# A change to a kernel

A Trainium2 kernel in raw Bass. Each change is traced through the code before it is run; then its result is given, and at the end why.

## The inputs

From the reference program:

~~~python
D_MODEL = 1024
BATCH = 1
SEQ = 256
DEPTH = 2
D_MIX = D_MODEL
HG_HEADS = 4
HG_DK = 128
HG_DV = 128
HG_W = HG_HEADS * HG_DV
HG_CHUNK = 64
NSA_HEADS = 8
NSA_KV_HEADS = 2
NSA_DH = 64
NSA_G = NSA_HEADS // NSA_KV_HEADS
NSA_W = NSA_HEADS * NSA_DH
KV_W = NSA_KV_HEADS * NSA_DH
CMP_BLOCK = 32
CMP_STRIDE = 16
CMP_HIDDEN = 128
SLC_BLOCK = 64
SLC_TOPK = 16
SLC_Q_BLOCK = 64
WINDOW = 512
Q_BLOCK = 128
FORCE_SCORE = 1e4
ROPE_THETA = 500000.0
ROPE_DIM = NSA_DH // 4
PLE_DIM = 256
RMS_EPS = 1e-6
IN_SPLITS = (HG_W,) * 5 + (NSA_W,) + (KV_W,) * 6 + (3 * NSA_HEADS, NSA_W)
IN_COLS = 5 * HG_W + NSA_W + 6 * KV_W + 3 * NSA_HEADS + NSA_W
N_EVEN = (DEPTH + 1) // 2
N_ODD = DEPTH // 2
LRU_WIDTH = D_MODEL // 2
LRU_HEADS = 8
LRU_HEAD_DIM = LRU_WIDTH // LRU_HEADS
LRU_CONV = 4
LRU_C = 8.0
LRU_MIN_RAD = 0.9
LRU_MAX_RAD = 0.999
SC_WIDTH = D_MODEL // 2
SC_CONV = 3
EVEN_IN = 2 * LRU_WIDTH + 3 * SC_WIDTH
SGU_WIDTH = D_MODEL // 2
SGU_HEADS = 8
CHUNK = 128
FOX_HEADS = 8
def setup_inputs(seed=0):
    out = dict(first_inputs(seed))
    for name, value in second_inputs(seed + 1).items():
        if name != "x":
            out[name + "_2"] = value
    return out
def setup_inputs(seed=0):
    import zlib
    import numpy as np
    out = dict(_drawn_inputs(seed))
    spreads = {}
    factors = {'hgrn_onorm_g': 4.602,
     'nsa_qnorm_g': 8.0,
     'nsa_knorm_g': 8.0,
     'cmp_pe': 4.902,
     'ple_norm_g': 5.378,
     'lru_ba_2': 8.0,
     'lru_bx_2': 5.257,
     'sgu_norm_2': 5.59,
     'fox_bf_2': 4.945,
     'sgu_b_2': 2.892}
    for name, (base, spread) in spreads.items():
        noise = np.random.default_rng([zlib.crc32(name.encode()), seed]).standard_normal(out[name].shape)
        drawn = base * np.exp(spread * noise) if base else spread * noise
        out[name] = __import__('jax').numpy.asarray(drawn.astype(out[name].dtype))
    for name, factor in factors.items():
        out[name] = (out[name] * factor).astype(out[name].dtype)
    return out
~~~

## The kernel

This version passes the check below. Parts that the changes do not touch are left out, as marked.

~~~python
from contextlib import ExitStack
import numpy as np
import concourse.bass as bass
from concourse import mybir
P = 128
T = 256
NT = T // P
D = 1024
ND = D // P
DEPTH = 2
HALF = 512
NH4 = HALF // P
IN1 = 4376
PLE = 256
FF = 2816
NFF = FF // P
# ... lines 17 to 21 left out
SLOTS = 3
PANEL = 2048
# ... lines 24 to 37 left out
def const_table():
    p = np.arange(P)
    parts = [("ident", np.eye(P)), ("ones", np.ones((P, P))),
# ... lines 41 to 73 left out
NCONST = max(a + n for a, n in CONST_COLS.values())
# ... lines 75 to 83 left out
NVEC = _n
NVT = (NVEC + P - 1) // P
# ... lines 86 to 106 left out
NKH = ND // 2
# ... lines 108 to 117 left out
    def put(key, src, c0, n, split=True):
# ... lines 119 to 134 left out
LOADS, LOAD_NO, SPLIT_NO = panel_plan()
# ... lines 136 to 139 left out
SPLIT_KEYS = list(SPLIT_NO)
def build(nc, a, out):
    fills = {}
    bank_fills = [0] * 8
    with ExitStack() as ctx:
# ... lines 145 to 147 left out
        def sem(name):
            if name not in sems:
                sems[name] = ctx.enter_context(nc.semaphore(name))
            return sems[name]
        PS = ctx.enter_context(nc.psum_tensor("ps", [P, 4096], F32))
        ps = [PS[:, 512 * b:512 * (b + 1)] for b in range(8)]
        psum_full = [sem(f"psum_full{b}") for b in range(8)]
        psum_free = [sem(f"psum_free{b}") for b in range(8)]
        panel_landed = [sem(f"panel_landed{s}") for s in range(SLOTS)]
        high_ready, low_ready = sem("panel_high_ready"), sem("panel_low_ready")
        panel_free = {}
        order_of = {}
        high_from = {}
        split_from = {}
        def v3(t, n, off=0):
            w = t.shape[1] - off
            return t[:, off:off + w].rearrange("p (n w) -> p n w", n=n)
        H = sb("residual", ND * T)
        XH, XL = sb("input_high", ND * T, F32R), sb("input_low", ND * T, F32R)
        SQ = sb("squares", ND * T)
        RAW = sb("panels", SLOTS * PANEL)
        HI, LO = sb("panels_high", SLOTS * PANEL, F32R), sb("panels_low", SLOTS * PANEL, F32R)
        Y = UW = XF = SQ
        RINV = sb("rinv", T)
        CN = sb("consts", NCONST)
        LM = sb("level_masks", NBLK_LVL * BLK, I32)
        AB = sb("decay_blocks", 8 * BLK)
        VC = sb("vectors", NVT * P)
        IDB = sb("ident_bf16", P, BF16)
        NGB = sb("causal_neg_bf16", P, BF16)
# ... lines 178 to 180 left out
        SPC = sb("lru_rate", 40)
        W2 = sb("cmp_w2", 256)
        FK = sb("forget_key", 2048)
# ... lines 184 to 190 left out
        QN = sb("q_nope", 1024)
        QP = sb("query", 1024)
        U = nc.alloc_sbuf_tensor_at("unscaled", [P, 4096], F32R, offset=unscaled_at)
        assert nc.sbuf_base == unscaled_at + 4 * 4096
        QR = sb("q_rope", 1024)
        AC = sb("decay_cross", 512)
        VT = sb("values_nsa", 512)
        GT = sb("nsa_gates", 48)
# ... lines 199 to 206 stand in the diff
        VCB = sb("cmp_values", 512)
        HID = sb("cmp_hidden", 64)
        HIDV = sb("cmp_hidden_rep", P)
        KC = sb("cmp_k", 64)
# ... lines 211 to 217 left out
        raw, high_slots, low_slots = ([t[:, s * PANEL:(s + 1) * PANEL] for s in range(SLOTS)] for t in (RAW, HI, LO))
        def const(name):
            at, n = CONST_COLS[name]
            return CN[:, at:at + n]
        def vec(name, n=0, m=1):
            at = VEC_AT[name] + n
            return VC[:, at:at + m]
        h3, xf3, sq3, xh3, xl3 = (v3(t, ND) for t in (H, XF, SQ, XH, XL))
        ident = const("ident")
# ... lines 227 to 244 left out
        xt = FK[:, :].rearrange("p (n d) -> p n d", n=NT)
# ... lines 246 to 248 left out
        vrows = v3(QN, 8)
# ... lines 250 to 252 left out
        def full(eng, name):
            b, k = fills[name]
            eng.wait_ge(psum_full[b], k + 1)
        def free(name):
            return psum_free[fills[name][0]]
        def drained(eng, name):
            b, k = fills[name]
            eng.wait_ge(psum_free[b], k + 1)
        def bank(name):
            return ps[fills[name][0]]
        agenda = {l: [] for l in range(2 * DEPTH)}
        normed_last = {}
        vec_dmas = []
        for name, rows in VEC_ROWS:
# ... lines 267 to 271 left out
            while done_rows < rows:
                at = VEC_AT[name] + done_rows
                n = min(rows - done_rows, P - at % P)
                for c0 in ((0, 64) if wide64 else (0,)):
# ... lines 276 to 285 stand in the diff
        sq_ready, sq_folded = sem("squares_ready"), sem("squares_folded")
        rinv_ready = sem("rinv_ready")
        xf_ready, xh_ready = sem("normed_f32_ready"), sem("normed_high_ready")
        xn_ready = sem("normed_ready")
# ... lines 290 to 324 left out
        gains = {2 * l: ("norm_g", 8 * l) for l in range(DEPTH)}
        gains.update({2 * DEPTH: ("mix0_norm_2", 0), 2 * DEPTH + 1: ("ffn_norm_2", 0),
                      2 * DEPTH + 2: ("mix1_norm_2", 0), 2 * DEPTH + 3: ("ffn_norm_2", 8)})
        unscaled_no = {n: i for i, n in enumerate(gains)}
        uh_ready, u_ready = sem("unscaled_high_ready"), sem("unscaled_ready")
        forget_gate_ready = sem("hg_forget_sigmoid_ready")
        lru_conv_ready = sem("lru_conv_ready")
        first_taps_done, gate_taps_ready = sem("ffn_first_taps_done"), sem("ffn_last_gate_taps_ready")
# ... lines 333 to 338 stand in the diff
        @block.tensor
        def _(pe):
            last_done = [None]
            def begin(name, b):
                k = bank_fills[b]
                bank_fills[b] += 1
                fills[name] = (b, k)
                if k > 0:
                    pe.wait_ge(psum_free[b], k)
                return ps[b]
            def done(name, ins):
                order_of[name] = len(order_of)
                ins.then_inc(psum_full[fills[name][0]], 1)
                last_done[0] = name
            next_split = [SLOTS]
            def release(key):
                b, k = fills[last_done[0]]
                freed(key, (psum_full[b], k + 1), order_of[last_done[0]])
# ... lines 357 to 368 left out
            def landed(key):
                n = LOAD_NO[key]
                pe.wait_ge(panel_landed[n % SLOTS], LANDED[n])
            def split(key):
                pe.wait_ge(low_ready, SPLIT_NO[key] + 1)
            def raw_panel(key, nk=ND, n=512):
                return raw[LOAD_NO[key] % SLOTS][:, 0:nk * n].rearrange("p (k n) -> p k n", k=nk)
            def parts(key, nk=ND, n=256):
                s = SPLIT_NO[key] % SLOTS
                return [t[s][:, 0:nk * n].rearrange("p (k n) -> p k n", k=nk) for t in (high_slots, low_slots)]
            def product3(dst, w, x, start, stop, **kw):
                pe.matmul(dst, w[1], x[0], start=start, stop=False if not kw else True, **kw)
                pe.matmul(dst, w[0], x[1], start=False, stop=False if not kw else True, **kw)
                return pe.matmul(dst, w[0], x[0], start=False, stop=stop, **kw)
            def chunk(dst, w, col, mixed=None, normed=None):
                for k in range(ND):
                    if mixed is not None:
                        pe.wait_ge(y_ready, 4 * mixed + k // 2 + 1)
                    if normed is not None:
                        pe.wait_ge(xn_ready, 8 * normed + k + 1)
# ... lines 389 to 402 left out
            def two_chunks(name, b, key, mixed=None, normed=None):
                begin(name, b)
                split(key)
                for j in range(2):
                    ins = chunk(ps[b][:, j * T:(j + 1) * T], parts(key), j * P, mixed if j == 0 else None,
                                normed if j == 0 else None)
                done(name, ins)
                release(key)
            def first_two(names, b, keys, nidx, sum_bank=0, sum_at=None):
                x = [(uh[k], ul[k]) if nidx in gains else (xh3[:, k, :], xl3[:, k, :]) for k in range(ND)]
                for i in range(2):
                    if names:
                        begin(names[i], b[i])
                    split(keys[i])
                    for k in range(ND):
                        if sum_at == (i, k):
                            folded_sum(nidx, sum_bank)
                        if i == 0 and nidx in gains:
                            pe.wait_ge(u_ready, 8 * unscaled_no[nidx] + k + 1)
                        elif i == 0:
                            pe.wait_ge(xn_ready, 8 * nidx + k + 1)
                        for j in range(2):
                            ins = product3(ps[b[i]][:, j * T:(j + 1) * T],
                                           [t[:, k, j * P:(j + 1) * P] for t in parts(keys[i])],
                                           x[k], k == 0 and j == 0, True, skip_group_check=True)
                    if names:
                        done(names[i], ins)
                        release(keys[i])
                    else:
                        ins.then_inc(psum_full[b[i]], 1)
# ... lines 433 to 449 left out
            def norm_sum(nidx, b=0, quarters=range(4)):
                for g in quarters:
                    if g == 0:
                        begin(f"ms{nidx}", b)
                    pe.wait_ge(sq_ready, 4 * nidx + g + 1)
                    for c in (2 * g, 2 * g + 1):
                        ins = pe.matmul(ps[b][:, 0:T], ones, sq3[:, c, :], start=(c == 0), stop=(c == ND - 1))
                    if g == 3:
# ... lines 458 to 478 stand in the diff
                    begin(f"{tag}S{r}_{u}", b[r])
                for n in range(NT):
                    w, c = (n + 1) * P, n * P
                    for r in range(2):
# ... lines 483 to 510 left out
            def values(tag, u, pidx, vals, o, start, close=None):
# ... lines 512 to 514 left out
                for r in range(2):
                    pe.matmul(o[64 * r:64 * r + 64, :], vals(0, r), pt_lo[bb][:, r, :],
                              start=start, stop=True, skip_group_check=True)
                    ins = pe.matmul(o[64 * r:64 * r + 64, P:T], vals(1, r), pt_hi[bb][:, r, :],
                                    start=False, stop=True, skip_group_check=True)
                if close:
                    done(close, ins)
# ... lines 522 to 546 stand in the diff
                    for m in range(DEPTH):
                        begin(f"p{m}", 1 + m)
                        for k in range(2):
                            for n in range(NT):
                                ins = pe.transpose(ps[1 + m][:, k * T + n * P:k * T + (n + 1) * P],
                                                   ptok[:, m * NT + n, k * P:(k + 1) * P], ident)
                        done(f"p{m}", ins)
                def level(n, g):
                    if n == 0:
                        pe.wait_ge(hg_ready, l + 1)
                        drained(pe, f"hq{g}_{l}")
# ... lines 558 to 758 left out
                def output_rows(g, ks):
# ... lines 760 to 763 left out
                    for j in range(2):
                        for k in ks:
                            pe.wait_ge(y_ready, 4 * l + k // 2 + 1)
                            ins = product3(ps[b][:, j * T:(j + 1) * T], [t[:, k, j * P:(j + 1) * P] for t in parts(key)],
                                           (xh3[:, k, :], xl3[:, k, :]), k == 0 and j == 0, True,
                                           skip_group_check=True)
# ... lines 770 to 818 left out
            for l in range(DEPTH):
                L = DEPTH + l
                todo = noting(L)
                if l == 0:
                    def panels(*names):
                        for name, b in names:
                            for g in range(2):
                                two_chunks(f"{name}{g}", b + g, (f"{name}{g}", L),
                                           normed=nidx if (name, g) == ("ga", 0) else None)
# ... lines 828 to 841 left out
                else:
# ... lines 843 to 896 left out
                    def output_rows(g, ks):
# ... lines 898 to 901 left out
                        for j in range(2):
                            for k in ks:
                                pe.wait_ge(y_ready, 4 * L + k // 2 + 1)
                                ins = product3(ps[b][:, j * T:(j + 1) * T], [t[:, k, j * P:(j + 1) * P] for t in parts(key)],
                                               (xh3[:, k, :], xl3[:, k, :]), k == 0 and j == 0, True,
                                               skip_group_check=True)
# ... lines 908 to 953 left out
                def down(par, i, close=False, first=False):
# ... lines 955 to 962 left out
                    for g in range(4):
                        if first:
                            begin(f"down{g}_{l}", 4 + g)
                        for j in range(2):
                            c = slice((2 * g + j) * P, (2 * g + j + 1) * P)
                            for k in range(2):
                                ins = product3(ps[4 + g][:, j * T:(j + 1) * T], [w[i][:, k, c] for i in range(2)],
                                               (gh3[par][:, k, :], gl3[par][:, k, :]),
                                               first and j == 0 and k == 0, True,
                                               skip_group_check=True)
# ... lines 973 to 1008 left out
            for g in range(4):
                n, c0 = g % 2, 4 * (g // 2)
                begin(f"out{g}", 1 + g)
                for j in range(4):
                    if n == 0:
                        pe.wait_ge(xf_ready, 8 * nidx + c0 + j + 1)
# ... lines 1015 to 1017 left out
        def _(act):
# ... lines 1019 to 1023 left out
            def f(dst, src, func, **kw):
                return nc.scalar.activation(dst, src, func, **kw)
            def copy_out(name, dst, src):
                full(act, name)
                nc.scalar.copy(dst, src).then_inc(free(name), 1)
            def high_part(n, slot, size=PANEL, when=None, landed=None):
                if landed is None:
                    landed = LANDED[n]
                act.wait_ge(panel_landed[n % SLOTS], landed)
                if when is not None:
                    act.wait_ge(*when)
                nc.scalar.copy(high_slots[slot][:, 0:size], raw[n % SLOTS][:, 0:size]).then_inc(high_ready, 1)
            next_high = [0]
            def split_high(place, most=len(SPLIT_KEYS)):
                while next_high[0] < most:
                    q = next_high[0]
                    key = SPLIT_KEYS[q]
                    if q >= SLOTS and split_from.get(q, 1 << 30) > place or len(key) == 3 and \
                            key not in (("gate", key[1], 0), ("value", key[1], 0)):
                        break
                    n = LOAD_NO[key]
                    high_part(n, q % SLOTS, panel_size(n), panel_free[SPLIT_KEYS[q - SLOTS]] if q >= SLOTS else None)
                    high_from[q] = place
                    next_high[0] += 1
            def split_after(name):
                split_high(order_of[name])
            def input_high(nidx):
                for c in range(ND):
                    act.wait_ge(xf_ready, 8 * nidx + c + 1)
                    nc.scalar.copy(xh3[:, c, :], xf3[:, c, :]).then_inc(xh_ready, 1)
            def mixed_high(m, names, quarters=range(4)):
                for g in quarters:
# ... lines 1056 to 1058 left out
                        drained(act, names[g - 2])
                    nc.scalar.copy(XH[:, g * 512:(g + 1) * 512], Y[:, g * 512:(g + 1) * 512]).then_inc(yh_ready, 1)
            def log_exp():
                nc.scalar.preload_act_table_set(LOG_EXP)
            def unscaled_high(nidx, g):
# ... lines 1064 to 1079 stand in the diff
                f(RINV[:, :], bank(f"ms{nidx}")[:, 0:T], ACT.Ln, bias=EPSC[:, 0:1],
                  scale=1.0 / D).then_inc(free(f"ms{nidx}"), 1)
                drained(act, f"ms{nidx}")
                f(RINV[:, :], RINV[:, :], ACT.Exp, scale=-0.5).then_inc(rinv_ready, 1)
                if nidx < 4 * DEPTH:
                    input_high(nidx)
            def head_rinv(names, dst, width, n):
                for j, name in enumerate(names):
                    full(act, name)
                    w = n // len(names)
                    f(dst[:, j * w:(j + 1) * w], bank(name)[:, 0:w], ACT.Ln, bias=EPSC[:, 0:1],
                      scale=1.0 / width).then_inc(free(name), 1)
# ... lines 1092 to 1104 left out
                    ins.then_inc(free(name), 1)
            def turned_copies(tag, u, pidx):
                bb = pidx % 2
                copy_out(f"{tag}A{u}", pt_lo[bb].rearrange("p r t -> p (r t)"), bank(f"{tag}A{u}")[:, :])
# ... lines 1109 to 1131 stand in the diff
                    squares(nidx, lambda g: act.wait_ge(h_ready, 4 * l + g - 3), quarters=(3,))
# ... lines 1133 to 1139 stand in the diff
                    f(KQ[:, s], FG[:, s], ACT.Sigmoid, scale=-1.0)
# ... lines 1141 to 1147 stand in the diff
                    split_after(f"hi{n}_{l}")
                if l == 0:
                    for m in range(DEPTH):
                        copy_out(f"p{m}", PTR[:, m * 512:(m + 1) * 512], bank(f"p{m}")[:, :])
                log_exp()
# ... lines 1153 to 1157 left out
                for place, step, *arg in agenda[l]:
                    if step == "copy" and arg[0] in tanh_dest:
# ... lines 1160 to 1164 left out
                        f(tanh_dest[arg[0]], dest[arg[0]], ACT.Tanh, scale=0.5).then_inc(gate_tanh_ready, 1)
                    elif step == "copy":
                        name, dst = f"{arg[0]}_{l}", dest[arg[0]]
                        copy_out(name, dst, bank(name)[:, 0:dst.shape[1]])
                        if arg[0] == "nq1":
                            drained(act, name)
                            f(SQ[:, 0:1024], QN[:, :], ACT.Square).then_inc(qsq_ready, 1)
# ... lines 1172 to 1180 left out
                    elif step == "k_square":
# ... lines 1182 to 1184 left out
                        f(UK[:, 0:512], KN[:, :], ACT.Square).then_inc(ksq_ready, 1)
                    elif step == "gates":
                        for n in range(NT):
# ... lines 1188 to 1190 left out
                            f(gates[:, n, :], bank(name)[:, 2 * P:VV], ACT.Exp, scale=-1.0).then_inc(free(name), 1)
# ... lines 1192 to 1197 left out
                    elif step == "hidden":
                        full(act, f"hid_{l}")
                        f(SS[:, 0:64], bank(f"hid_{l}")[:, 0:64], ACT.Exp, scale=-1.0).then_inc(hid_exp_ready, 1)
# ... lines 1201 to 1217 left out
                    elif step == "cmp_kv":
# ... lines 1219 to 1221 left out
                        f(KC[:, 32:64], KC[:, 0:32], ACT.Square).then_inc(kcsq_ready, 1)
                    elif step == "o_square":
# ... lines 1224 to 1226 left out
                        f(SQ[:, 0:1024], QP[:, :], ACT.Square).then_inc(osq_ready, 1)
# ... lines 1228 to 1275 left out
            for l in range(DEPTH):
                if l == 0:
# ... lines 1278 to 1307 left out
                    for c in range(4):
                        ins = f(QR[:, c * T:(c + 1) * T], HZ[:, c * T:(c + 1) * T], ACT.Tanh,
                                scale=SPC[:, 4 + c:5 + c])
# ... lines 1311 to 1395 left out
                def rounds(par, i, first=False, last=False):
# ... lines 1397 to 1416 left out
                    for half in range(2):
# ... lines 1418 to 1422 left out
                        for j in range(2):
# ... lines 1424 to 1426 left out
                            ins = f(glu[par][:, c, :], src, ACT.Identity,
                                    scale=VC[:, bass.ds(m + (w0 + 2 * 2 * NFF), 1)],
# ... lines 1429 to 1456 left out
            for g in range(4):
                n, c0 = g % 2, 512 * (g // 2)
# ... lines 1459 to 1464 left out
        def _(dve):
            steps = [0]
            V = nc.vector
            def step(ins):
                steps[0] += 1
                ins.then_inc(dve_step, 1)
            def settle():
                dve.wait_ge(dve_step, steps[0])
# ... lines 1473 to 1477 left out
            def normed(nidx, gain, g0):
                dve.wait_ge(rinv_ready, nidx + 1)
                if nidx > 0:
                    full(dve, normed_last[nidx - 1])
                def chunk_low(c):
                    dve.wait_ge(xh_ready, 8 * nidx + c + 1)
                    V.tensor_tensor(xl3[:, c, :], xf3[:, c, :], xh3[:, c, :].bitcast(F32),
                                    ALU.subtract).then_inc(xn_ready, 1)
                for c in range(ND):
                    V.scalar_tensor_tensor(xf3[:, c, :], h3[:, c, :], vec(gain, g0 + c), RINV[:, :],
                                           ALU.mult, ALU.mult).then_inc(xf_ready, 1)
                    if nidx < 4 * DEPTH and c > 0:
                        chunk_low(c - 1)
                if nidx < 4 * DEPTH:
                    chunk_low(ND - 1)
            def unscaled_low(nidx, g):
                for c in (2 * g, 2 * g + 1):
                    dve.wait_ge(uh_ready, 8 * unscaled_no[nidx] + c + 1)
                    V.scalar_tensor_tensor(ul[c], h3[:, c, :], vec(gains[nidx][0], gains[nidx][1] + c),
                                           uh[c].bitcast(F32), ALU.mult, ALU.subtract).then_inc(u_ready, 1)
# ... lines 1498 to 1503 left out
            def scale_out(name, dst, factor=None):
                full(dve, name)
                scaled(dst, bank(name)[:, :], factor).then_inc(free(name), 1)
            def mixed_low(m, i):
                s = slice(i * 512, (i + 1) * 512)
                dve.wait_ge(yh_ready, 4 * m + i + 1)
                V.tensor_tensor(XL[:, s], Y[:, s], XH[:, s].bitcast(F32), ALU.subtract).then_inc(y_ready, 1)
            def low_part(n, slot, count, size=PANEL):
                dve.wait_ge(high_ready, count)
                V.tensor_tensor(low_slots[slot][:, 0:size], raw[n % SLOTS][:, 0:size], high_slots[slot][:, 0:size].bitcast(F32),
                                ALU.subtract).then_inc(low_ready, 1)
            next_low = [0]
            def split_low(place, most=len(SPLIT_KEYS)):
                while next_low[0] < most and next_low[0] in high_from and high_from[next_low[0]] <= place:
                    q = next_low[0]
                    n = LOAD_NO[SPLIT_KEYS[q]]
                    low_part(n, q % SLOTS, q + 1, panel_size(n))
                    next_low[0] += 1
            def split_after(name):
                split_low(order_of[name])
# ... lines 1524 to 1547 left out
            def fold(nidx, g):
                dve.wait_ge(sq_ready, 4 * nidx + g + 1)
                settle()
                ins = V.tensor_tensor(SQ[:, 0:512], SQ[:, 0:512], SQ[:, g * 512:(g + 1) * 512], ALU.add)
                if g == 3:
                    ins.then_inc(sq_folded, 1)
                else:
                    step(ins)
# ... lines 1556 to 1573 left out
            def add_out(prefix, suffix, nidx):
# ... lines 1575 to 1585 left out
                if prefix == "down" and nidx < 4 * DEPTH:
                    for g in range(1, 4):
                        fold(nidx, g)
            V.memset(EPSC[:, 0:1], EPS)
            V.memset(EPSC[:, 1:2], 1.0).then_inc(eps_ready, 1)
# ... lines 1591 to 1610 stand in the diff
            for l in range(DEPTH):
                V.tensor_tensor(e[:, 4 * l:4 * l + 4], lb[:, 4 * l:4 * l + 4], mx, ALU.subtract)
# ... lines 1613 to 1618 stand in the diff
            for l in range(DEPTH):
                step(V.tensor_tensor(e[:, 4 * l:4 * l + 4], e[:, 4 * l:4 * l + 4], mx, ALU.mult))
            settle()
            V.tensor_tensor(LB[:, 0:4], e[:, 0:4], e[:, 0:4], ALU.subtract)
# ... lines 1623 to 1628 stand in the diff
                link(V.reciprocal(s, s))
                link(V.tensor_tensor(s, s, z, ALU.mult))
                link(V.tensor_tensor(s2, s, s, ALU.mult))
                link(V.tensor_scalar(q, s2, 1.0 / 19, None, ALU.mult))
# ... lines 1633 to 1640 left out
            for l in range(DEPTH):
# ... lines 1642 to 1646 left out
                for g in range(2):
                    split_after(f"hf{g}_{l}")
                dve.wait_ge(forget_gate_ready, 2 * l + 2)
                for c in range(4):
                    low, rest = LB[:, 4 * l + c:4 * l + c + 1], LB[:, 8 + 4 * l + c:8 + 4 * l + c + 1]
                    s = slice(c * T, (c + 1) * T)
                    step(V.tensor_scalar(FG[:, s], FG[:, s], rest, low, ALU.mult, ALU.add))
# ... lines 1654 to 1659 stand in the diff
                    full(dve, name)
                    if n == 0:
                        dve.wait_ge(masks_landed, 16)
                    ad4 = v3(AD, 8)[:, 4 * g:4 * g + 4, :]
# ... lines 1664 to 1859 left out
            for l in range(DEPTH):
# ... lines 1861 to 2018 left out
                def rounds(par, i, first=False, last=False):
# ... lines 2020 to 2045 left out
                    for back in (1, 2):
                        if back == 2:
                            dve.wait_ge(first_back_done, 2 * i + (par + 1 + FF_ROUNDS * l))
                        for half in (1,) if last else range(2):
# ... lines 2050 to 2056 left out
                            if back == 2:
                                ins.then_inc(first_taps_done if first else psum_free[2 * par + half], 1)
# ... lines 2059 to 2070 left out
                    V.tensor_tensor(gl3[par], hidden[par], gh3[par].bitcast(F32), ALU.subtract).then_inc(act_ready, 1)
# ... lines 2072 to 2077 left out
                next_low[0] = q0 + 3 * FF_ROUNDS
                split_after(f"ffn_up{l}")
                add_out("down", f"_{l}", nidx)
            normed(nidx, "final_norm_2", 0)
            for g in (1, 3):
                full(dve, f"out{g}")
# ... lines 2084 to 2090 stand in the diff
            def slot_empty(n):
                if n >= SLOTS:
                    key = LOADS[n - SLOTS][0]
                    if key in SPLIT_NO:
                        sp.wait_ge(low_ready, SPLIT_NO[key] + 1)
                    else:
                        sp.wait_ge(*panel_free[key])
            def load_panel(n):
                (name, l, *r), src, c0, cols = LOADS[n]
                slot_empty(n)
                w = {"gate": "ffn_up_2", "value": "ffn_up_2", "down": "ffn_down_2"}.get(src, src)
                w = a[w][l % DEPTH if a[w].shape[0] == DEPTH else 0]
                if src == "cmp_w1":
                    w, c0 = w[c0], 0
                elif src in ("gate", "value"):
                    c0 = r[0] * T + (FF if src == "value" else 0)
                elif src == "down":
                    w, c0, cols = w[r[0] * T:(r[0] + 1) * T], 0, D
                nk = w.shape[0] // P
                parts = [(c0, cols)] if len(LOADS[n][0]) == 3 else pieces(name, c0, cols)
                if name in BY_ROWS:
                    nk = NKH
                    w = w[int(name[-1]) * NKH * P:(int(name[-1]) + 1) * NKH * P]
                width, at = sum(m for _, m in parts), 0
                dst = raw[n % SLOTS][:, 0:nk * width].rearrange("p (k n) -> p k n", k=nk)
                for c, m in parts:
                    sp.dma_start(dst[:, :, at:at + m],
# ... lines 2118 to 2130 stand in the diff
            sp.dma_start(BF[0:8, 0:1], a["fox_bf_2"].rearrange("a h -> h a")).then_inc(bias_landed, 16)
            def ffn(l):
                n0, q0 = LOAD_NO[("gate", l, 0)], SPLIT_NO[("gate", l, 0)]
                def round_loads(par, i):
                    for kind in range(3):
                        n = n0 + 3 * par + 2 + kind
                        sp.wait_ge(low_ready, 6 * i + (q0 + 3 * par + kind))
# ... lines 2138 to 2144 left out
                        sp.dma_start(dst, src).then_inc(panel_landed[n % SLOTS], 16)
                for n in range(n0 + 2, n0 + 8):
                    load_panel(n)
                with sp.Fori(1, FF_ROUNDS // 2) as i:
                    round_loads(0, i)
# ... lines 2150 to 2156 stand in the diff
                    if l > 0:
                        b, k = fills[f"vc_{l - 1}"]
                        sp.wait_ge(psum_full[b], k + 1)
                    for c0, kv in ((0, 0), (64, 0), (P, 1)):
                        sp.dma_start(W2[:, c0:c0 + 64], a["cmp_w2"][l, kv]).then_inc(w2_landed, 16)
                if name == "vb0":
                    sp.wait_ge(bd_zeroed, 1)
                    for at, w in ((0, "lru_wa_2"), (512, "lru_wx_2")):
                        src = a[w][0].rearrange("(c r) i j -> r i c j", r=2)
                        for r in range(2):
                            dst = PB[64 * r:64 * r + 64, at:at + 512].rearrange("p (c m) -> p c m", c=4)
                            sp.dma_start(dst[:, :, 64 * r:64 * r + 64], src[r]).then_inc(bd_landed, 16)
# ... lines 2169 to 2177 left out
            for g in (1, 3):
                drained(sp, f"out{g}")
# ... lines 2180 to 2200 left out
~~~

## The check

Each version is built for the chip and then run in the instruction-level simulator with its race detector on. The run must end, and the outputs must be finite and agree with the reference within bounds. A version can fail by a data race, a semaphore race, a deadlock, NaN or inf, wrong values, a read of memory that it has not written, or a refusal by the build. The simulator fills memory that was never written with NaN and refuses most reads of bytes that still belong to an earlier tile.

## Change 1, to the kernel above

~~~diff
--- before.py
+++ after.py
@@ -199,8 +199,10 @@
         KN = sb("k_normed", 512)
         UK = sb("k_rope_terms", 1024)
         KZ = sb("k_padded", 2048)
+        first_low_at = nc.sbuf_base
         PB = sb("probs", 2 * 768)
         PT = sb("probs_t", 2 * 768)
+        U0L = nc.alloc_sbuf_tensor_at("first_unscaled_low", [P, ND * T], F32R, offset=first_low_at)
         SC = sb("cmp_scores", 256)
         SS = sb("small", 256)
         PCT = sb("cmp_probs_t", 256)
@@ -276,10 +278,14 @@
                     vec_dmas.append((at // P, at % P, n, c0, c0 + (64 if wide64 else P),
                                      src[done_rows:done_rows + n, :]))
                 done_rows += n
+        gain_dma, vec_dmas = vec_dmas[0], vec_dmas[1:]
         N_VEC_DMAS = len(vec_dmas)
         pool_vec_landed = sem("vectors_landed_by_pool")
-        const_landed, masks_landed = sem("const_landed"), sem("level_masks_landed")
-        x_landed, p_landed, vec_landed = sem("x_landed"), sem("p_landed"), sem("vec_landed")
+        ident_landed, const_landed, masks_landed = sem("ident_landed"), sem("const_landed"), sem("level_masks_landed")
+        x_landed = [sem(f"x_half{h}_landed") for h in range(2)]
+        p_landed, vec_landed, gain_rows_landed = sem("p_landed"), sem("vec_landed"), sem("first_gain_rows_landed")
+        half_landed, half_high, half_low = (sem("first_half_landed"), sem("first_half_high_ready"),
+                                            sem("first_half_low_ready"))
         w2_landed, bd_landed, sgu_landed = sem("cmp_w2_landed"), sem("lru_weights_landed"), sem("sgu_landed")
         bias_landed, bt_landed = sem("forget_bias_landed"), sem("sgu_bias_landed")
         eps_ready, bd_zeroed = sem("eps_ready"), sem("lru_weights_zeroed")
@@ -333,6 +339,8 @@
         ul, uh = ([U[:, (s * ND + c) * T:(s * ND + c + 1) * T] for c in range(ND)] for s in range(2))
         first_up = v3(KQ, 4)
         GH, GL = sb("ffn_hidden_high", 1024, F32R), sb("ffn_hidden_low", 1024, F32R)
+        first_uh = [(GH, GL)[c // 4][:, (c % 4) * T:(c % 4 + 1) * T] for c in range(ND)]
+        first_ul = [U0L[:, c * T:(c + 1) * T] for c in range(ND)]
         hidden = [v3(VH[:, par * 512:(par + 1) * 512], 2) for par in range(2)]
         gh3, gl3 = ([v3(t[:, par * 512:(par + 1) * 512], 2) for par in range(2)] for t in (GH, GL))
         block = ctx.enter_context(nc.Block())
@@ -458,21 +466,60 @@
                         done(f"ms{nidx}", ins)
             def folded_sum(nidx, b=0):
                 begin(f"ms{nidx}", b)
-                pe.wait_ge(sq_folded, nidx)
+                pe.wait_ge(sq_folded, nidx + 1)
                 for c in range(2):
                     ins = pe.matmul(ps[b][:, 0:T], ones, sq3[:, c, :], start=(c == 0), stop=(c == 1))
                 done(f"ms{nidx}", ins)
             def product(name, b, n, lhs, rhs):
                 begin(name, b)
                 done(name, pe.matmul(ps[b][:, 0:n], lhs, rhs, start=True, stop=True))
-            pe.wait_ge(const_landed, 16)
-            pe.wait_ge(x_landed, 32)
-            for g in range(4):
-                begin(f"x{g}", g)
-                for j in range(4):
-                    c, n = 2 * g + j // 2, j % 2
-                    ins = pe.transpose(ps[g][:, j * P:(j + 1) * P], xt[:, n, c * P:(c + 1) * P], ident)
-                done(f"x{g}", ins)
+            pe.wait_ge(ident_landed, 16)
+            pe.wait_ge(gain_rows_landed, 16)
+            begin("gain", 5)
+            done("gain", pe.transpose(ps[5][:, 0:16], vrows[0:16, 0, :], ident[0:16, 0:16]))
+            for h in range(2):
+                pe.wait_ge(x_landed[h], 16)
+                for g in (2 * h, 2 * h + 1):
+                    b = (0, 3, 4, 7)[g]
+                    begin(f"x{g}", b)
+                    for j in range(4):
+                        c, n = 2 * g + j // 2, j % 2
+                        ins = pe.transpose(ps[b][:, j * P:(j + 1) * P], xt[:, n, c * P:(c + 1) * P], ident)
+                    done(f"x{g}", ins)
+            def turn_vectors():
+                by_pool = len(vec_dmas[0::2])
+                pe.wait_ge(vec_landed, 16 * (N_VEC_DMAS - by_pool))
+                pe.wait_ge(pool_vec_landed, 16 * by_pool)
+                for g in range((NVT + 3) // 4):
+                    b = (0, 7)[g]
+                    begin(f"vec{g}", b)
+                    for j in range(min(4, NVT - 4 * g)):
+                        r = min(P, NVEC - (4 * g + j) * P)
+                        ins = pe.transpose(ps[b][:, j * P:j * P + r], vrows[0:r, 4 * g + j, :], ident[0:r, 0:r])
+                    done(f"vec{g}", ins)
+            def first_four():
+                for i, (name, key) in enumerate((f"{w}{g}", (f"{w}{g}", 0)) for w in ("hf", "hq") for g in range(2)):
+                    b = 1 + i
+                    begin(f"{name}_0", b)
+                    if i > 0:
+                        split(key)
+                    for k in range(ND):
+                        if i == 0:
+                            if k == 0:
+                                pe.wait_ge(half_low, 1)
+                            if k == NKH:
+                                split(key)
+                            pe.wait_ge(u_ready, k + 1)
+                        if (i, k) == (2, 4):
+                            folded_sum(0, 6)
+                        for j in range(2):
+                            ins = product3(ps[b][:, j * T:(j + 1) * T],
+                                           [t[:, k, j * P:(j + 1) * P] for t in parts(key)],
+                                           (first_uh[k], first_ul[k]), k == 0 and j == 0, True, skip_group_check=True)
+                    done(f"{name}_0", ins)
+                    release(key)
+                    if i == 1:
+                        turn_vectors()
             def scores(tag, u, q, keys, forget=None):
                 b = [2 * (u % 2) + 2 + r for r in range(2)]
                 for r in range(2):
@@ -522,25 +569,20 @@
             def output(tag, l):
                 for g in range(4):
                     two_chunks(f"{tag}{g}", 3 + g, (f"wo{g}", l), mixed=l if g == 0 else None)
-            norm_sum(0)
-            by_pool = len(vec_dmas[2::3])
-            pe.wait_ge(vec_landed, 16 * (N_VEC_DMAS - by_pool))
-            pe.wait_ge(pool_vec_landed, 16 * by_pool)
-            for g in range((NVT + 3) // 4):
-                begin(f"vec{g}", 4 + g)
-                for j in range(min(4, NVT - 4 * g)):
-                    r = min(P, NVEC - (4 * g + j) * P)
-                    ins = pe.transpose(ps[4 + g][:, j * P:j * P + r], vrows[0:r, 4 * g + j, :], ident[0:r, 0:r])
-                done(f"vec{g}", ins)
             def noting(l):
                 return lambda step: agenda[l].append((len(order_of) - 1, *step))
             nidx, pidx = 0, 0
             for l in range(DEPTH):
                 todo = noting(l)
-                first_two([f"hf{g}_{l}" for g in range(2)], (1, 2), [(f"hf{g}", l) for g in range(2)], nidx,
-                          0, (0, 7) if l > 0 else None)
-                for g in range(2):
-                    two_chunks(f"hq{g}_{l}", 3 + g, (f"hq{g}", l), normed=nidx if g == 0 else None)
+                if l == 0:
+                    first_four()
+                    pe.wait_ge(const_landed, 16)
+                    pe.wait_ge(xn_ready, ND)
+                else:
+                    first_two([f"hf{g}_{l}" for g in range(2)], (1, 2), [(f"hf{g}", l) for g in range(2)], nidx,
+                              0, (0, 7))
+                    for g in range(2):
+                        two_chunks(f"hq{g}_{l}", 3 + g, (f"hq{g}", l), normed=nidx if g == 0 else None)
                 tokens([f"hi{n}_{l}" for n in range(NT)], 5, [(f"hi{h}", l) for h in range(2)])
                 if l == 0:
                     pe.wait_ge(p_landed, 16)
@@ -1064,16 +1106,16 @@
                 for c in (2 * g, 2 * g + 1):
                     f(uh[c], h3[:, c, :], ACT.Identity, scale=vec(gains[nidx][0], gains[nidx][1] + c)).then_inc(uh_ready, 1)
             def squares(nidx, ready, between=None, quarters=range(4)):
-                if 3 in quarters and (nidx == 0 or nidx not in gains):
+                if 3 in quarters and nidx not in gains:
                     log_exp()
                 for g in quarters:
                     ready(g)
-                    if nidx > 0 and nidx in gains:
+                    if nidx in gains:
                         unscaled_high(nidx, g)
                     f(sq3[:, 2 * g:2 * g + 2, :], h3[:, 2 * g:2 * g + 2, :], ACT.Square).then_inc(sq_ready, 1)
                     if between and g < 3:
                         between(g)
-                if 3 in quarters and nidx > 0 and nidx in gains:
+                if 3 in quarters and nidx in gains:
                     log_exp()
             def norm(nidx):
                 full(act, f"ms{nidx}")
@@ -1109,23 +1151,42 @@
                 copy_out(f"{tag}B{u}", pt_hi[bb].rearrange("p r t -> p (r t)"), bank(f"{tag}B{u}")[:, 0:T])
                 b, k = fills[f"{tag}B{u}"]
                 turned[pidx] = (psum_full[b], k + 1)
-            act.dma_start(CN[:, :], a["const_table"]).then_inc(const_landed, 16)
-            for tile, r, n, c0, c1, src in vec_dmas[0::3]:
-                act.dma_start(vrows[r:r + n, tile, c0:c1], src).then_inc(vec_landed, 16)
+            act.dma_start(CN[:, 0:2 * P], a["const_table"][:, 0:2 * P]).then_inc(ident_landed, 16)
+            tile, r, n, c0, c1, src = gain_dma
+            act.dma_start(vrows[r:r + n, tile, c0:c1], src).then_inc(gain_rows_landed, 16)
             turned = {}
-            act.wait_ge(eps_ready, 1)
-            squares(0, lambda g: drained(act, f"x{g}"))
+            log_exp()
+            copy_out("gain", VC[:, 0:16], bank("gain")[:, 0:16])
+            drained(act, "gain")
+            for g in range(4):
+                full(act, f"x{g}")
+                for c in (2 * g, 2 * g + 1):
+                    f(first_uh[c], bank(f"x{g}")[:, (c % 2) * T:(c % 2 + 1) * T], ACT.Identity,
+                      scale=vec("norm_g", c)).then_inc(uh_ready, 1)
+                if g == 0:
+                    act.wait_ge(half_landed, 16)
+                    nc.scalar.copy(high_slots[0][:, 0:PANEL // 2], raw[0][:, 0:PANEL // 2]).then_inc(half_high, 1)
+                if g == 2:
+                    act.wait_ge(panel_landed[0], 16)
+                    nc.scalar.copy(high_slots[0][:, PANEL // 2:], raw[0][:, PANEL // 2:]).then_inc(high_ready, 1)
+                    high_from[0] = -1
+                    next_high[0] = 1
+            def first_squares(g):
+                drained(act, f"x{g}")
+                f(sq3[:, 2 * g:2 * g + 2, :], h3[:, 2 * g:2 * g + 2, :], ACT.Square).then_inc(sq_ready, 1)
             split_high(-1, 2)
+            first_squares(0)
+            split_high(-1)
+            for g in range(1, 4):
+                first_squares(g)
+            split_after("hf0_0")
             for g in range((NVT + 3) // 4):
-                n = min(512, NVEC - 512 * g)
-                copy_out(f"vec{g}", VC[:, 512 * g:512 * g + n], bank(f"vec{g}")[:, 0:n])
-            drained(act, f"vec{(NVT + 3) // 4 - 1}")
-            for g in range(4):
-                unscaled_high(0, g)
-            split_high(-1)
-            norm(0)
+                s, n = 16 if g == 0 else 0, min(512, NVEC - 512 * g)
+                copy_out(f"vec{g}", VC[:, 512 * g + s:512 * g + n], bank(f"vec{g}")[:, s:n])
             act.wait_ge(dve_part, 1)
             f(SPC[:, 8:20], SPC[:, 8:20], ACT.Exp).then_inc(act_part, 1)
+            split_after("hf1_0")
+            norm(0)
             nidx, pidx = 0, 0
             for l in range(DEPTH):
                 if l > 0:
@@ -1133,7 +1194,7 @@
                     split_after(f"pg3_{l - 1}")
                     norm(nidx)
                 nidx += 1
-                split_after(f"hf0_{l}")
+                split_after(f"hf0_{l}" if l > 0 else "hq0_0")
                 for g in range(2):
                     drained(act, f"hf{g}_{l}")
                     s = slice(g * 512, (g + 1) * 512)
@@ -1141,7 +1202,8 @@
                     f(FG[:, s], FG[:, s], ACT.Sigmoid).then_inc(forget_gate_ready, 1)
                     split_after(f"hf{g}_{l}")
                 for g in range(2):
-                    copy_out(f"hq{g}_{l}", QP[:, g * 512:(g + 1) * 512], bank(f"hq{g}_{l}")[:, :])
+                    if l > 0:
+                        copy_out(f"hq{g}_{l}", QP[:, g * 512:(g + 1) * 512], bank(f"hq{g}_{l}")[:, :])
                     split_after(f"hq{g}_{l}")
                 for n in range(NT):
                     copy_out(f"hi{n}_{l}", vh[:, n, :], bank(f"hi{n}_{l}")[:, :])
@@ -1591,20 +1653,34 @@
             for t in (AD, AB, KZ, KCZ):
                 V.memset(t[:, :], 0.0)
             step(V.memset(ZR[:, :], 0.0))
-            dve.wait_ge(const_landed, 16)
-            V.tensor_copy(IDB[:, :], ident)
-            step(V.tensor_copy(NGB[:, :], const("causal_neg")))
-            for g in range(4):
-                full(dve, f"x{g}")
+            def first_unscaled_low(g):
+                for c in (2 * g, 2 * g + 1):
+                    dve.wait_ge(uh_ready, c + 1)
+                    V.scalar_tensor_tensor(first_ul[c], bank(f"x{g}")[:, (c % 2) * T:(c % 2 + 1) * T], vec("norm_g", c),
+                                           first_uh[c].bitcast(F32), ALU.mult, ALU.subtract).then_inc(u_ready, 1)
+            def residual_out(g):
                 V.tensor_copy(H[:, g * 512:(g + 1) * 512], bank(f"x{g}")[:, :]).then_inc(free(f"x{g}"), 1)
-            settle()
+            first_unscaled_low(0)
+            dve.wait_ge(half_high, 1)
+            V.tensor_tensor(low_slots[0][:, 0:PANEL // 2], raw[0][:, 0:PANEL // 2],
+                            high_slots[0][:, 0:PANEL // 2].bitcast(F32), ALU.subtract).then_inc(half_low, 1)
+            first_unscaled_low(1)
+            first_unscaled_low(2)
+            dve.wait_ge(high_ready, 1)
+            V.tensor_tensor(low_slots[0][:, PANEL // 2:], raw[0][:, PANEL // 2:],
+                            high_slots[0][:, PANEL // 2:].bitcast(F32), ALU.subtract).then_inc(low_ready, 1)
+            next_low[0] = 1
+            first_unscaled_low(3)
+            residual_out(0)
             split_low(-1, 2)
+            for g in range(1, 4):
+                residual_out(g)
+            split_low(-1)
+            for g in range(1, 4):
+                fold(0, g)
+            split_after("hf0_0")
             for g in range((NVT + 3) // 4):
                 drained(dve, f"vec{g}")
-            for g in range(4):
-                unscaled_low(0, g)
-            split_low(-1)
-            normed(0, "norm_g", 0)
             lb = vec("hgrn_lb", 0, 8)
             mx, e = LB[:, 16:20], SPC[:, 8:16]
             link(V.tensor_tensor(mx, lb[:, 0:4], lb[:, 4:8], ALU.max))
@@ -1613,6 +1689,7 @@
             lam = vec("lru_lambda_2", 0, 4)
             V.scalar_tensor_tensor(SPC[:, 16:20], lam, -1.0, lam, ALU.mult, ALU.min).then_inc(dve_part, 1)
             V.tensor_scalar(GQ[:, :], vec("nsa_qnorm_g", 0, 2), 0.125, None, ALU.mult)
+            split_after("hf1_0")
             dve.wait_ge(act_part, 1)
             link(V.tensor_tensor(mx, e[:, 0:4], e[:, 4:8], ALU.add))
             link(V.reciprocal(mx, mx))
@@ -1623,6 +1700,12 @@
             link(V.tensor_tensor(LB[:, 4:8], e[:, 0:4], e[:, 4:8], ALU.add))
             link(V.tensor_tensor(LB[:, 4:8], LB[:, 4:8], e[:, 0:4], ALU.subtract))
             link(V.tensor_scalar(LB[:, 8:16], LB[:, 0:8], -1.0, 1.0, ALU.mult, ALU.add))
+            normed(0, "norm_g", 0)
+            split_after("hq0_0")
+            def bf16_tables():
+                dve.wait_ge(const_landed, 16)
+                V.tensor_copy(IDB[:, :], ident)
+                step(V.tensor_copy(NGB[:, :], const("causal_neg")))
             def recurrence_rate():
                 z, s, s2, q = SPC[:, 16:20], SPC[:, 20:24], SPC[:, 24:28], SPC[:, 28:32]
                 link(V.tensor_scalar(s, z, 2.0, None, ALU.add))
@@ -1654,6 +1737,9 @@
                     ins = V.tensor_scalar(KQ[:, s], KQ[:, s], rest, None, ALU.mult)
                 ins.then_inc(hg_ready, 1)
                 if l == 0:
+                    for g in range(2):
+                        scale_out(f"hq{g}_0", QP[:, g * 512:(g + 1) * 512])
+                    bf16_tables()
                     recurrence_rate()
                 def level(n, g):
                     name = f"lv{n}_{g}_{l}"
@@ -2084,7 +2170,7 @@
                 V.tensor_copy(FK[:, g * 512:(g + 1) * 512], bank(f"out{g}")[:, :]).then_inc(free(f"out{g}"), 1)
         @block.gpsimd
         def _(pool):
-            for tile, r, n, c0, c1, src in vec_dmas[2::3]:
+            for tile, r, n, c0, c1, src in vec_dmas[0::2]:
                 pool.dma_start(vrows[r:r + n, tile, c0:c1], src).then_inc(pool_vec_landed, 16)
         @block.sync
         def _(sp):
@@ -2118,13 +2204,18 @@
                                  w[:, c:c + m].rearrange("(k p) n -> p k n", p=P)).then_inc(panel_landed[n % SLOTS], 16)
                     at += m
             xsrc = a["x"][0].rearrange("(n p) d -> p n d", p=P)
-            for h in range(NT):
-                sp.dma_start(xt[:, h, :], xsrc[:, h, :]).then_inc(x_landed, 16)
-            load_panel(0)
+            first = a["w_in"][0].rearrange("(k p) n -> p k n", p=P)
+            for h in range(2):
+                sp.dma_start(xt[:, :, HALF * h:HALF * (h + 1)], xsrc[:, :, HALF * h:HALF * (h + 1)]).then_inc(x_landed[h], 16)
+                c0 = LOADS[0][2]
+                sp.dma_start(v3(RAW, SLOTS * ND)[:, NKH * h:NKH * (h + 1), :],
+                             first[:, NKH * h:NKH * (h + 1), c0:c0 + T]).then_inc((half_landed, panel_landed[0])[h], 16)
             load_panel(1)
-            for tile, r, n, c0, c1, src in vec_dmas[1::3]:
+            load_panel(2)
+            for tile, r, n, c0, c1, src in vec_dmas[1::2]:
                 sp.dma_start(vrows[r:r + n, tile, c0:c1], src).then_inc(vec_landed, 16)
-            load_panel(2)
+            load_panel(3)
+            sp.dma_start(CN[:, 2 * P:], a["const_table"][:, 2 * P:]).then_inc(const_landed, 16)
             sp.dma_start(ptok.rearrange("p (l n) d -> p l n d", l=DEPTH),
                          a["p"][:, 0].rearrange("l (n p) d -> p l n d", p=P)).then_inc(p_landed, 16)
             sp.dma_start(LM[:, :], a["mask_table"]).then_inc(masks_landed, 16)
@@ -2150,7 +2241,7 @@
                     round_loads(1, i)
                 load_panel(n0 + 3 * FF_ROUNDS - 1)
             for n, (key, *_) in enumerate(LOADS):
-                if n >= SLOTS and (len(key) == 2 or key[0] != "down" and key[2] == 0):
+                if n > SLOTS and (len(key) == 2 or key[0] != "down" and key[2] == 0):
                     load_panel(n)
                 name, l, *r = key
                 if name == "cmp0":
~~~

### Trace

1. Hunks in order.
 - U0L, 2048 F32R columns, is overlaid on PB and PT.
 - `gain_dma` is peeled off `vec_dmas`. New semaphores are ident_landed, x_landed[2], gain_rows_landed, half_landed, half_high and half_low.
 - `first_uh` lives in GH/GL and `first_ul` in U0L.
 - PE: `sq_folded` waits become `nidx + 1`. "gain" goes to bank 5, x0..x3 to banks 0, 3, 4, 7, and vec0/vec1 to 0, 7. `first_four` uses banks 1..4, and ms0 uses bank 6.
 - ACT: split const DMA, gain copy, scaled copies straight from PSUM, halved panel 0, reordered squares; the `eps_ready` wait is gone; hq copies leave ACT for l = 0.
 - DVE: low parts straight from PSUM, H copies, folds, later `normed(0)`, hq copies, late bf16 tables.
 - Pool and SP: vector DMAs in halves, x by column halves, panel 0 by k halves, `load_panel(3)` early, loop from `n > SLOTS`.

2. Space of U0L. PB and PT are 1536 columns each, so 6144 + 6144 = 12288 bytes. U0L takes 8192 bytes from `first_low_at`, so it fits inside them. Whether `alloc_sbuf_tensor_at` moves `sbuf_base` is not printed beyond the assert after U; no finding rests on that. PE reads U0L until hq1_0. Printed work before then touches FG, KQ, LB, SPC, QP and XH/XL, not PB or PT. The buffer behind `ptok` is left out.

3. Does the gain path have a writer before its reader? ACT DMAs `vrows[r:r+n]`, and PE waits `gain_rows_landed, 16` and `ident_landed, 16`. It transposes 16 rows into `ps[5][:, 0:16]`. ACT copies to `VC[:, 0:16]` and does `drained(act, "gain")` before using `vec("norm_g", c)`. DVE sees VC through `uh_ready`. vec0 later skips those 16 columns with `s = 16`. Ident and ones are the first two constants, which are the columns 0:256 covered.

4. Vector DMA counts: Pool issues `[0::2]`, SP `[1::2]`, and PE waits 16·by_pool and 16·(N − by_pool). The counts sum to N with the gain DMA excluded, so both waits are met by their own increments.

5. Panel 0. `v3(RAW, 24)` has width 6144/24 = 256. h = 0 fills k 0..3 and h = 1 fills k 4..7, which is the layout `parts` reads. ACT waits half_landed 16, then panel_landed[0] 16. DVE waits half_high 1, then high_ready 1. PE waits half_low 1 at k = 0 and low_ready 1 at k = 4. Load 3 overwrites raw[0] only after low_ready ≥ 1, which comes after both subtractions in DVE order and both ACT reads. The unseen `pieces` would matter only if hf0 had several.

6. Deadlock by hand. Orders are gain 0, x0..x3 1..4, hf0 5, hf1 6, vec0 7, vec1 8, ms0 9, hq0 10, hq1 11.
 - PE hf0 needs u_ready 8 and low_ready 1, neither of which needs PE beyond x3. hf1 needs low_ready 2 from `split_low(-1, 2)`.
 - vec0 waits psum_free[0] ≥ 1 and vec1 psum_free[7] ≥ 1, both from `residual_out`.
 - hq0 needs low_ready 3. At k = 4, ms0 needs sq_folded 1, which DVE gives after sq_ready 4.
 - hq1 needs low_ready 4: ACT high part q = 3 waits psum_full[1] ≥ 1 and load 3, whose slot needs only low_ready 1.
 - ACT then copies vec, waits dve_part, does Exp (act_part), and then high q = 4. DVE waits high_ready 5 before act_part. ACT gives both without needing anything further from DVE.
 - `norm(0)` and `normed(0)` alternate through rinv, xf and xh. q = 5 follows on both engines.
 The chain advances.

7. `sq_folded`: `folded_sum` waited nidx before, when nidx 0 did not fold. `fold(0, 3)` now adds one, so nidx + 1 is the matching count. Fold 1 reads quarters 0 and 1 after sq_ready 2 and a `settle()`. `normed` overwrites SQ only after rinv_ready 1, hence after ms0 has read it.

8. The removed `eps_ready` wait: EPSC is read in `norm(0)`. ACT has by then waited dve_part 1 and psum_free of x0..x3, all raised by DVE instructions later than the memset. That orders the read. `const_landed` is waited by PE before `tokens` and by DVE in `bf16_tables`; the earlier printed consts are only ident and ones.

9. Do ACT and DVE meet in one PSUM bank in the new prologue? ACT for g = 0 issues two reads of bank 0: c = 0 reads columns 0:256 and c = 1 reads 256:512, each with `.then_inc(uh_ready, 1)`. DVE runs `dve.wait_ge(uh_ready, c + 1)`, so for c = 0 it waits only for 1. It then reads `bank("x0")[:, 0:256]` while ACT's c = 1 read of the same bank, on all four quadrants, is the next thing ACT does. No line makes DVE wait for uh_ready 2 before its first read, and no line makes ACT hold c = 1 back.

10. The same for g = 1: DVE c = 2 waits 3, and ACT c = 3 still reads bank 3. For g = 3, c = 6 waits 7, and ACT c = 7 reads bank 7. DVE may lag there, but order is not enforced. The Trainium skill's PSUM page says two engines on one bank and quadrant at once raise a collision, with ScalarE-read against VectorE-read included even at disjoint columns, and that the colliding reads mostly return wrong data. By bytes alone this is read against read, so a detector that looks only at writes would be silent.

11. Does `residual_out` repeat it? It follows uh_ready 8, when all ACT reads of these banks are finished. PE's writes to banks 0, 3, 4, 7 wait for psum_free. The only pair left open is step 9's.

12. The hq copies: `scale_out` raises `free` once, as `copy_out` did, and PE's `drained(pe, f"hq{g}_{l}")` still holds. Bank 5's next fill waits for the gain copy.

13. Weighing. Synchronisation of bytes, counts and progress holds through the printed lines. The one fault found is the unordered ScalarE/VectorE pair in banks 0, 3, 4, 7, first met at c = 0 against c = 1 in bank 0. It is nearly certain to overlap, since both start on the same uh_ready event. The forecast is a bank conflict. The doubt is whether two reads of disjoint columns are reported; if not, the version most likely passes.

Verdict before the run: it fails with a data race (chance of passing: 46 in 100).

### Result

The version failed with a data race.

~~~text
PsumBankConflict: PSUM bank conflict (core 0): DVE READ(ps) and the earlier Activation READ(ps) both use PSUM bank 0, partitions 0-31, and nothing orders them: the earlier instruction is Activation instruction #5 and engine DVE is only synchronized with Activation instructions through #4.
Prior Instruction I-7034 : ACT Activation out=[dt.float32r@ffn_hidden_high_set+256:[[1024, 128], [1, 256]]] in=[dt.float32@ps_set+256:[[4096, 128], [1, 256]], 0, dt.float32@vectors_set+1:[[640, 128], [1, 1]], 0] func=ActivationFunctionType.Identity  update:S[unscaled_high_ready]++1
Current Instruction I-8620 : DVE TensorScalarPtr wait:S[unscaled_high_ready]>=1 out=[dt.float32r@first_unscaled_low_50_set:[[2048, 128], [1, 256]]] in=[dt.float32@ps_set:[[4096, 128], [1, 256]], dt.float32@vectors_set:[[640, 128], [1, 1]], dt.float32@ffn_hidden_high_set:[[1024, 128], [1, 256]]] op0=AluOpType.mult reverse0=False op1=AluOpType.subtract reverse1=False apply_transpose=False is_tensor_scalar_addr=False is_scalar_tensor_tensor=True is_tensor_tensor_scan=False negate_second_output=False  update:S[unscaled_ready]++1
~~~

## Trying a fix

Step 9 found this fault. The DVE instruction I-8620 waits for `unscaled_high_ready` 1 and reads bank 0 from column 0, while Activation #5, I-7034, reads its columns from 256; DVE is ordered only through #4. A repair can order both Activation reads of each bank before the first DVE read of it.

~~~diff
--- before.py
+++ after.py
@@ -1656,5 +1656,5 @@
             def first_unscaled_low(g):
                 for c in (2 * g, 2 * g + 1):
-                    dve.wait_ge(uh_ready, c + 1)
+                    dve.wait_ge(uh_ready, 2 * g + 2)
                     V.scalar_tensor_tensor(first_ul[c], bank(f"x{g}")[:, (c % 2) * T:(c % 2 + 1) * T], vec("norm_g", c),
                                            first_uh[c].bitcast(F32), ALU.mult, ALU.subtract).then_inc(u_ready, 1)
~~~

Each group g now waits for 2g + 2 increments, the last of which comes from the second Activation read of that bank, so banks 0, 3, 4 and 7 are all covered. Activation issues each pair with no wait on DVE between, and eight increments satisfy g = 3, so no deadlock arises. `residual_out` already follows the eighth. The remaining risk is a hidden fault in left-out lines: the place of `ptok` against `first_unscaled_low`, or readers of QP after its copies moved to DVE. Chance of passing: 82 in 100.

The patched version passed the check.

The run confirms that `dve.wait_ge(uh_ready, 2 * g + 2)` cures the fault: both Activation reads of each x bank now come before the DVE reads of it. It gives up only the overlap of the pair's first DVE read with the second Activation read. The wait's repeat for the second c of a pair adds no order. No second fault showed in the simulator; the patched version was not run on a chip.

## Why change 1 failed

Two engines on one PSUM bank and quadrant must be ordered, reads against reads and disjoint columns included; the rule comes from the message and the Trainium skill's PSUM page. Before the change only DVE read the x banks, and both tensor operands of its low parts came from SBUF (`h3`, `uh`). Where such reads overlap on a chip, the page gives `PSUM_COLLISION` and mostly wrong data.

The trace in hindsight. Step 9 decided it, and step 10 supplied the read-against-read rule; both hold. The result settles step 13's doubt: two reads of disjoint columns in one bank are reported. Step 13's reason for the overlap is wrong, though its fault is right: only the DVE read waits for a `uh_ready` count, while Activation's second read waits for no such event and simply follows the first in its own queue. The missing order makes the fault; how likely the overlap is was not measured. The patched version also bears out, in the simulator only, the closures on progress and counts in steps 4 to 8. Step 2 left the builder's `sbuf_base` behaviour and the buffer behind `ptok` open, and step 5 left `pieces` open; those rest on code that is not printed, and none touches the fault.

To carry over. When a change makes a second engine access a PSUM bank, check that each of its accesses is ordered, before or after, against every access of the other engine to the same bank and quadrant, not just those to the same columns; reads against reads count.
